# A change to a kernel

A Trainium2 kernel in raw Bass. Each change is traced through the code before it is run; then its result is given, and at the end why.

## The inputs

From the reference program:

~~~python
D_MODEL = 1024
BATCH = 1
SEQ = 1024
DEPTH = 1
DEC_BATCH = 8
DEC_SEQ = 1
PAST_LEN = 256
PAGE_SIZE = 128
HEAD_DIM = 64
DIL_PAIRS = ((128, 1), (512, 4), (2048, 16))
N_DIL = 3
H_G = D_MODEL // 256
N_A_HEADS = N_DIL * H_G
H_B = D_MODEL // 128
A_W = N_A_HEADS * HEAD_DIM
B_W = H_B * HEAD_DIM
N_IN = 3 * A_W + 3 * B_W + 2 * D_MODEL
BLK = 128
Q_BLK = 128
ALIBI_MAX = 8.0
SB_BIAS_INIT = -6.0
N_GROUPS = 4
E_PER = 8
N_EXPERTS = N_GROUPS * E_PER
TOP_K = 2
D_EXPERT = D_MODEL // 2
PLE_DIM = 256
EPS = 1e-6
kernel_name = 'dilated_stickbreak_hmoe_decoder_step'
_drawn_inputs = setup_inputs
def setup_inputs(seed: int = 0) -> dict:
    key = jax.random.key(seed)
    ks = iter(jax.random.split(key, 40))
    nrm = lambda shape, scale: jax.random.normal(next(ks), shape, jnp.float32) * scale
    gain = lambda shape: 1.0 + nrm(shape, 0.02)
    n_pages = PAST_LEN // PAGE_SIZE
    used = DEC_BATCH * n_pages
    n_pool = used + max(1, used // 4)
    page_table = jax.random.permutation(next(ks), n_pool)[:used].reshape(DEC_BATCH, n_pages).astype(jnp.int32)
    return {
        'x_prompt': nrm((BATCH, SEQ, D_MODEL), 1.0),
        'x_sample': nrm((DEC_BATCH, DEC_SEQ, D_MODEL), 1.0),
        'cache_win1': nrm((DEPTH, DEC_BATCH, min(DIL_PAIRS[0][0], PAST_LEN), 2, H_G, HEAD_DIM), 1.0),
        'cache_win2': nrm((DEPTH, DEC_BATCH, min(DIL_PAIRS[1][0], PAST_LEN), 2, H_G, HEAD_DIM), 1.0),
        'cache_win3': nrm((DEPTH, DEC_BATCH, min(DIL_PAIRS[2][0], PAST_LEN), 2, H_G, HEAD_DIM), 1.0),
        'cache_sb': nrm((DEPTH, n_pool, PAGE_SIZE, 2, H_B, HEAD_DIM), 1.0),
        'page_table': page_table,
        'p_prompt': nrm((DEPTH, BATCH, SEQ, PLE_DIM), 1.0),
        'p_sample': nrm((DEPTH, DEC_BATCH, DEC_SEQ, PLE_DIM), 1.0),
        'g_mix': gain((DEPTH, D_MODEL)),
        'w_in': nrm((DEPTH, D_MODEL, N_IN), D_MODEL ** -0.5),
        'w_oa': nrm((DEPTH, H_G * HEAD_DIM, D_MODEL), (H_G * HEAD_DIM) ** -0.5),
        'w_ob': nrm((DEPTH, B_W, D_MODEL), B_W ** -0.5),
        'b_sb': SB_BIAS_INIT + nrm((DEPTH, H_B), 0.5),
        'w_out': nrm((DEPTH, D_MODEL, D_MODEL), D_MODEL ** -0.5),
        'g_moe': gain((DEPTH, D_MODEL)),
        'w_rg': nrm((DEPTH, D_MODEL, N_GROUPS), D_MODEL ** -0.5),
        'b_rg': nrm((DEPTH, N_GROUPS), 0.01),
        'w_re': nrm((DEPTH, D_MODEL, N_GROUPS * E_PER), D_MODEL ** -0.5),
        'b_re': nrm((DEPTH, N_GROUPS * E_PER), 0.01),
        'w_up': nrm((DEPTH, N_EXPERTS, D_MODEL, D_EXPERT), D_MODEL ** -0.5),
        'w_gate': nrm((DEPTH, N_EXPERTS, D_MODEL, D_EXPERT), D_MODEL ** -0.5),
        'w_down': nrm((DEPTH, N_EXPERTS, D_EXPERT, D_MODEL), D_EXPERT ** -0.5),
        'g_ple': gain((DEPTH, D_MODEL)),
        'w_pg': nrm((DEPTH, D_MODEL, D_MODEL), D_MODEL ** -0.5),
        'w_pp': nrm((DEPTH, PLE_DIM, D_MODEL), PLE_DIM ** -0.5),
        'g_final': gain((D_MODEL,)),
    }
def setup_inputs(seed=0):
    import zlib
    import numpy as np
    out = dict(_drawn_inputs(seed))
    spreads = {}
    factors = {'g_mix': 2.838,
     'b_sb': 2.972,
     'b_rg': 24.183,
     'b_re': 13.815,
     'g_ple': 59.159,
     'g_final': 7.838,
     'cache_sb': 8.0,
     'g_moe': 3.97}
    for name, (base, spread) in spreads.items():
        noise = np.random.default_rng([zlib.crc32(name.encode()), seed]).standard_normal(out[name].shape)
        drawn = base * np.exp(spread * noise) if base else spread * noise
        out[name] = __import__('jax').numpy.asarray(drawn.astype(out[name].dtype))
    for name, factor in factors.items():
        out[name] = (out[name] * factor).astype(out[name].dtype)
    return out
~~~

## The kernel

This version passes the check below. Parts that the changes do not touch are left out, as marked.

~~~python
from contextlib import ExitStack
import concourse.bass as bass
from concourse import mybir
F32 = mybir.dt.float32
F32R = mybir.dt.float32r
I32 = mybir.dt.int32
ALU = mybir.AluOpType
ACT = mybir.ActivationFunctionType
AX = mybir.AxisListType.X
P = 128
D = 1024
KD = D // P
SEQ = 1024
DEC = 8
NT = SEQ + DEC
QT = SEQ // P
TT = QT + 1
# ... lines 18 to 42 left out
HALVES = [slice(0, KD // 2), slice(KD // 2, KD)]
NEG = -1.0e30
QUADS, QUAD = 4, 32
# ... lines 46 to 48 left out
def need(eng, sem, value):
    if not isinstance(value, int) or value > 0:
        eng.wait_ge(sem, value)
# ... lines 52 to 69 left out
class Ahead:
    def __init__(self, g, hold, sem):
# ... lines 72 to 74 left out
        HALF = 2 * DEC * GW
# ... lines 76 to 110 left out
def norm_and_project(nc, g, x_of):
    ctx = ExitStack()
    with ctx:
        sb = lambda n, s, d=F32: ctx.enter_context(nc.sbuf_tensor(n, s, d))
        sem = lambda n: ctx.enter_context(nc.semaphore(n))
# ... lines 116 to 142 left out
        gm_in, table, ssq, mean, root, inv, scaled, turned = map(sem, (
# ... lines 144 to 217 left out
        def _(pe):
            def turn(it, b, kept):
                pe.wait_ge(zc_full, it * 2 * NSPLIT + (b + 1) * NSPLIT)
                for n, (t0, m) in enumerate(GROUPS if kept else ()):
                    need(pe, zk_full, it * 4 + (2 * b + n - 1 - 4 * QUERIES))
                    for t in range(t0, t0 + m):
                        last = pe.transpose(tp[n][:, t - t0, :], zc[:, b, t * P:(t + 1) * P], ident[:, :])
                    last.then_inc(tp_full, 1)
                need(pe, tail_read, it * 2 + (b - 1))
                if not (final(it) and b == 1):
                    pe.wait_ge(zc_full, it * 2 * NSPLIT + (b + 1) * NSPLIT + 1)
                pe.transpose(tail[b], zc[:, b, SEQ:NT], ident[:, :]).then_inc(tail_full, 1)
            def chunk_part(b, s, ks):
                t = slice(s * NS, (s + 1) * NS)
# ... lines 232 to 236 left out
            def token_turn(t):
# ... lines 238 to 242 left out
                last.then_inc(turned, 1)
# ... lines 244 to 259 left out
            def step(it, shift, kept):
                if first(it):
                    first_chunks()
                    turn(it, 0, kept)
                    return
                for b in range(2):
# ... lines 266 to 270 left out
                    if b == 1:
                        turn(it, 0, kept)
                    else:
                        turn(it - 1, 1, kept and not opens(it))
            each_pass(pe, step)
            turn(PASSES - 1, 1, True)
        @block.scalar
        def _(act):
# ... lines 279 to 285 left out
            def square(t):
                r = rows(t)
                act.wait_ge(x_in[t % R], 16 * (t // R + 1))
                need(act, ssq, t)
                act.activation(sq[0:r, :], xt[t % R][0:r, :], ACT.Square, accum_out=ss[0:r, t:t + 1]).then_inc(ssq, 1)
            def norm_root(t):
                r = rows(t)
                act.wait_ge(mean, t + 1)
                act.activation(rt[0:r, t:t + 1], rt[0:r, t:t + 1], ACT.Sqrt).then_inc(root, 1)
            act.wait_ge(table, 1)
            act.activation(rstd[:, 0:1], rt[:, 0:1], ACT.Sqrt).then_inc(table, 1)
            for t in range(2):
                square(t)
                norm_root(t)
            for t in range(TT):
                r = rows(t)
                if t + 2 < TT:
                    square(t + 2)
                    norm_root(t + 2)
                act.wait_ge(turned, t + 1)
# ... lines 306 to 329 left out
        def _(dve):
# ... lines 331 to 333 left out
            def norm_mean(t):
                r = rows(t)
                dve.wait_ge(ssq, t + 1)
                if t == 0:
                    dve.wait_ge(table, 2)
                dve.tensor_scalar(rt[0:r, t:t + 1], ss[0:r, t:t + 1], 1.0 / D, EPS, ALU.mult, ALU.add).then_inc(mean, 1)
            def norm_inv(t):
                r = rows(t)
                dve.wait_ge(root, t + 1)
                dve.reciprocal(rstd[0:r, t:t + 1], rt[0:r, t:t + 1]).then_inc(inv, 1)
            def normed(t):
                r = rows(t)
                dve.wait_ge(inv, t + 1)
                need(dve, turned, t - 1)
                dve.scalar_tensor_tensor(out=xn[t % 2][0:r, :], in0=xt[t % R][0:r, :], scalar=rstd[0:r, t:t + 1],
                                         in1=gm[0:r, :], op0=ALU.mult, op1=ALU.mult).then_inc(scaled, 1)
            def low(t):
                r, at = rows(t), slice(t * P, t * P + rows(t))
# ... lines 352 to 354 left out
            norm_mean(0)
            norm_inv(0)
            dve.wait_ge(gm_in, 16)
            for t in range(TT + 1):
                if t < TT:
                    normed(t)
                if t == 0:
                    norm_mean(1)
                    norm_inv(1)
                if t + 2 < TT:
                    norm_mean(t + 2)
                if t >= 1:
                    low(t - 1)
                if t + 2 < TT:
                    norm_inv(t + 2)
# ... lines 370 to 431 left out
def stick_and_gates(nc, g, c0):
    ctx = ExitStack()
    with ctx:
        sb = lambda n, s, d=F32: ctx.enter_context(nc.sbuf_tensor(n, s, d))
        sem = lambda n: ctx.enter_context(nc.semaphore(n))
        ps = lambda n, s: ctx.enter_context(nc.psum_tensor(n, s, F32))
# ... lines 438 to 441 left out
        AB, KB, HALF = 7, 4, 512
# ... lines 443 to 461 left out
        S = ps("s_S", [P, 2, HALF])
# ... lines 463 to 473 left out
        gwh_full, gwl_full, acc_full, gate_full = map(sem, ("s_wh_full", "s_wl_full", "s_acc_full", "s_gate_full"))
# ... lines 475 to 518 left out
        def _(sp):
# ... lines 520 to 532 left out
            for s in range(LAST + 1):
# ... lines 534 to 541 left out
                for c in range(CH):
                    if evict_at[c * NSPLIT + NSPLIT - 1] == s:
                        sp.wait_ge(gate_full, (c + 1) * NSPLIT)
                        sp.dma_start(gT[c0 + c, :, :], gate[:, c % 2, :]).then_inc(g_out[c % 2], 16)
        @block.tensor
        def _(pe):
            def scores(st, c):
# ... lines 549 to 552 left out
                for b in range(2):
                    h = slice(b * HD, (b + 1) * HD)
# ... lines 555 to 557 left out
            def turn(u):
                pe.wait_ge(a_full, u + 1)
                for n, (t0, m) in enumerate(turn_groups(unit(u)[2] + 1)):
                    if first[u] + n >= 2:
                        read, value = read_of(first[u] + n - 2)
                        pe.wait_ge(read, value)
                    for t in range(m):
                        last = pe.transpose(tp[(first[u] + n) % 2][:, t * P:(t + 1) * P],
                                            take[:, u % AB, (t0 + t) * P:(t0 + t + 1) * P], ident[:, :])
                    last.then_inc(tp_full, 1)
            def values(st):
# ... lines 569 to 573 left out
                for t in range(i + 1):
                    for b in range(2):
                        h = slice(b * HD, (b + 1) * HD)
                        last = pe.matmul(O[st % 2][h, 0:P], v[p_ % 2][:, t, h], aT[:, b, t * P:(t + 1) * P],
                                         start=(t == 0), stop=(t == i), skip_group_check=True)
                last.then_inc(o_full, 1)
            def gates(m0, m1):
                for m in range(m0, m1):
                    grp, x = divmod(m, M)
                    c, s = divmod(grp, NSPLIT)
                    t = slice(s * NS, (s + 1) * NS)
                    if x == 0:
                        pe.wait_ge(gwl_full, c + 1)
                        need(pe, gate_full, grp - 1)
                    kk, part = divmod(x, 3)
                    lhs = (gwl, gwh, gwh)[part]
                    rhs = (uh, ul, uh)[part]
                    last = pe.matmul(acc[grp % 2][:, 0:NS], lhs[:, c % 2, kk, :], rhs[:, kk, t], start=(x == 0),
                                     stop=(x == M - 1), skip_group_check=True)
                    if x == M - 1:
                        last.then_inc(acc_full, 1)
            for s in range(LAST + 1):
# ... lines 596 to 601 left out
                if live(s, TURN):
                    turn(s - TURN)
# ... lines 604 to 606 left out
        def _(act):
# ... lines 608 to 611 left out
            def evict(grp):
# ... lines 613 to 618 left out
                act.activation(gate[:, c % 2, s * NS:(s + 1) * NS], acc[grp % 2][:, 0:NS], ACT.Copy).then_inc(gate_full, 1)
            cut(0)
            act.preload_act_table_set("sigmoid_and_others")
            for s in range(LAST + 1):
# ... lines 623 to 630 left out
                if s < U and piece(s // 2, s % 2) > 0:
                    st, c = divmod(s, 2)
                    p_, n = st // QT, piece(st, c)
                    cols = slice(c * HALF, c * HALF + n)
                    if st % QT == 0 and c == 0:
                        act.wait_ge(minus_full, p_ + 1)
                    for b in range(2):
# ... lines 638 to 641 left out
                        act.activation(keep[:, u % KB, cols], S[:, b, 0:n], ACT.Sigmoid, scale=-SCALE,
# ... lines 643 to 645 left out
                        act.activation(take[:, u % AB, cols], S[:, b, 0:n], ACT.Sigmoid, scale=SCALE,
# ... lines 647 to 707 left out
def dilated(nc, g):
    ctx = ExitStack()
    with ctx:
        sb = lambda n, s, d=F32: ctx.enter_context(nc.sbuf_tensor("d_" + n, s, d))
        sem = lambda n: ctx.enter_context(nc.semaphore("d_" + n))
        ps = lambda n, s: ctx.enter_context(nc.psum_tensor("d_" + n, s, F32))
# ... lines 714 to 717 left out
        HALF = SEQ // 2
# ... lines 719 to 733 left out
        def queries(u):
            if u < QT:
                return slice(u * P, (u + 1) * P)
            half, r = divmod(u - QT, STRIDE)
            return slice(half * HALF + r, (half + 1) * HALF, STRIDE)
        def keys(u, x, m):
            if x == 0:
                return slice((u + 1 - m) * P, (u + 1) * P)
            return slice((u - QT) % STRIDE, m * HALF, STRIDE)
# ... lines 743 to 791 left out
        S = [[ps(f"S{n}{b}", [P, 512]) for b in range(2)] for n in range(2)]
# ... lines 793 to 882 left out
        def _(pool):
# ... lines 884 to 898 left out
            for kk in range(CB):
                pool.wait_ge(boh_full, kk + 1)
                pool.tensor_tensor(bol[:, kk, :], obT[:, kk, :], boh[:, kk, :], ALU.subtract).then_inc(bol_full, 1)
# ... lines 902 to 904 left out
        def _(pe):
            def scores(a):
# ... lines 907 to 909 left out
                for x, m in parts(u):
                    if u in (0, QT):
                        pe.wait_ge(qk_in[p_][x], 32)
                    for b in range(2):
                        h = slice(b * HD, (b + 1) * HD)
                        last = pe.matmul(S[a % 2][b][:, c:c + m * P], q[h, x, queries(u)], k[h, x, keys(u, x, m)],
                                         start=True, stop=True, skip_group_check=True)
# ... lines 917 to 919 left out
            def turn(a):
                p_, u = place(a)
                for b in range(2):
                    pe.wait_ge(p_full, 2 * a + b + 1)
                    need(pe, pT_full[b], a)
                    for t in range(width(u) // P):
                        c = START[u] + t * P
                        last = pe.transpose(tp[b][:, t * P:(t + 1) * P], row[:, b, c:c + P], ident[:, :])
                    last.then_inc(tp_full, 1)
# ... lines 929 to 943 left out
            def values(a, at_step):
# ... lines 945 to 956 left out
                for n, (x, t) in enumerate(tiles):
                    for b in range(2):
                        h = slice(b * HD, (b + 1) * HD)
                        last = pe.matmul(O[h, 0:P], v[:, x, t, h], pT[:, a % 2, b, n * P:(n + 1) * P],
                                         start=(n == 0), stop=(n == len(tiles) - 1), skip_group_check=True)
# ... lines 962 to 974 left out
            def other_part(s):
                for m in range(first_m[s], first_m[s] + plan[s]):
                    piece, x = divmod(m, M)
                    c, t = piece // NSPLIT, slice(piece % NSPLIT * NS, (piece % NSPLIT + 1) * NS)
                    kk, n = divmod(x, 3)
# ... lines 980 to 982 left out
                    if piece == 0 and n == 0:
                        pe.wait_ge(bol_full, kk + 1)
                    last = pe.matmul(yacc[:, 0:NS], (wol, woh, woh)[n][:, c % 2, kk, :], (boh, bol, boh)[n][:, kk, t],
                                     start=(x == 0), stop=(x == M - 1), skip_group_check=True)
                    if x == M - 1:
                        last.then_inc(yacc_full, 1)
            for s in range(LAST):
# ... lines 990 to 993 left out
                if s in at_turn:
                    turn(at_turn[s])
# ... lines 996 to 1010 left out
        def _(act):
# ... lines 1012 to 1034 left out
            for kk in range(CB):
                act.activation(boh[:, kk, :], obT[:, kk, :], ACT.Copy).then_inc(boh_full, 1)
# ... lines 1037 to 1146 left out
def decode_and_gates(nc, g, chunks):
    ctx = ExitStack()
    with ctx:
        sb = lambda n, s, d=F32: ctx.enter_context(nc.sbuf_tensor(n, s, d))
        sem = lambda n: ctx.enter_context(nc.semaphore(n))
        ps = lambda n, s: ctx.enter_context(nc.psum_tensor(n, s, F32))
# ... lines 1153 to 1185 left out
        s_pick = small[:, 288:288 + QUADS]
# ... lines 1187 to 1213 left out
        gwh_full, gwl_full, acc_full, gate_full = map(sem, ("g_wh_full", "g_wl_full", "g_acc_full", "g_gate_full"))
# ... lines 1215 to 1237 left out
        def _(pool):
# ... lines 1239 to 1268 left out
            for j in range(QUADS):
                then(pool.affine_select(out=by_head(d_mask, H_G), in_=by_head(d_mask, H_G), compare_op=ALU.not_equal, fill=1.0,
                                        base=-(QUAD + H_G) * j, pattern=[[-QUADS * H_G, DEC // QUADS], [-1, H_G], [0, HD]],
                                        channel_multiplier=1))
            d_pick_v = d_pick.rearrange("p (x j) -> p x j", j=QUADS)
            rows_of = [[-QUADS * H_G, DEC // QUADS], [-(QUAD + H_G), QUADS]]
# ... lines 1275 to 1280 left out
            then(pool.affine_select(out=s_pick, in_=s_pick, compare_op=ALU.is_ge, fill=0.0, base=0, pattern=[[-QUAD, QUADS]],
                                    channel_multiplier=1))
            pool.affine_select(out=s_pick, in_=s_pick, compare_op=ALU.is_ge, fill=0.0, base=QUAD - 1, pattern=[[QUAD, QUADS]],
# ... lines 1284 to 1287 left out
            for j in range(QUADS):
                mask = pool.affine_select(out=by_head(s_mask, H_B), in_=by_head(s_mask, H_B), compare_op=ALU.not_equal, fill=1.0,
                                          base=-(QUAD + H_B) * j, pattern=[[0, 1], [-1, H_B], [0, HD]], channel_multiplier=1)
                if j < QUADS - 1:
# ... lines 1292 to 1383 left out
        def _(act):
# ... lines 1385 to 1393 left out
            def evict(grp):
# ... lines 1395 to 1401 left out
                act.activation(gate[:, c % 2, x * NS:(x + 1) * NS], acc[grp % 3][:, 0:NS], ACT.Copy).then_inc(gate_full, 1)
                if x == NSPLIT - 1:
                    act.wait_ge(gate_full, grp + 1)
# ... lines 1405 to 1433 left out
        def _(pe):
            def gates(grp, between):
                c, x = divmod(grp, NSPLIT)
                t = slice(x * NS, (x + 1) * NS)
                pe.wait_ge(gwl_full, c + 1)
                need(pe, gate_full, grp - 2)
                for kk in range(KD):
                    last = products(pe, acc[grp % 3][:, 0:NS], gwh[:, c % 2, kk, :], gwl[:, c % 2, kk, :], uh[:, kk, t],
                                    ul[:, kk, t], kk == 0, kk == KD - 1)
                    if kk == KD - 1:
                        last.then_inc(acc_full, 1)
                    if between and kk in (KD // 4 - 1, KD - 1):
                        between(kk // 4)
            def dilated_values(half):
                for x in range(2):
                    for j in range(QUADS):
                        last = pe.matmul(o_bank[0][j * QUAD:(j + 1) * QUAD, half * GW:(half + 1) * GW], pT[:, x, :],
                                         V[:, x, half * QUADS + j, :], start=(x == 0), stop=(x == 1), skip_group_check=True,
                                         tile_position=(0, j * QUAD))
                if half == 1:
                    last.then_inc(o_full, 1)
            def stick_values(half):
                if half == 0:
                    pe.wait_ge(d_own_full, 1)
                for x in range(PG):
                    for j in range(QUADS):
                        last = pe.matmul(o_bank[half][j * QUAD:(j + 1) * QUAD, :], aT[:, x, half * QUAD:(half + 1) * QUAD],
                                         PV[:, half * QUADS + j, x, :], start=(x == 0), stop=(x == PG - 1),
                                         skip_group_check=True, tile_position=(0, j * QUAD))
                last.then_inc(o_full, 1)
            def dilated_outputs():
                pe.wait_ge(d_own_full, 1)
                for c in range(2):
                    for half in range(2):
                        at = half * GW + c * P
                        last = pe.matmul(oT_ps[:, c, :], d_own[:, at:at + P], d_pick, start=(half == 0), stop=(half == 1),
                                         skip_group_check=True)
                last.then_inc(oT_full, 1)
            def stick_outputs():
                pe.wait_ge(s_own_full, 2)
                for c in range(CB):
                    for half in range(2):
                        last = pe.matmul(eoT_ps[:, c, half * QUADS:(half + 1) * QUADS], s_own[half][:, c * P:(c + 1) * P],
                                         s_pick, start=True, stop=True, skip_group_check=True)
# ... lines 1478 to 1512 left out
def merge_and_residual(nc, g, x_of):
    ctx = ExitStack()
    with ctx:
        sb = lambda n, s, d=F32: ctx.enter_context(nc.sbuf_tensor(n, s, d))
        sem = lambda n: ctx.enter_context(nc.semaphore(n))
        ps = lambda n, s: ctx.enter_context(nc.psum_tensor(n, s, F32))
        KA, RAW, SLOTS_, XT, BANK, RING = 2, 4, 3, 3, 512, 6
# ... lines 1520 to 1539 left out
        raw = flat2[:, 0:RAW * D].rearrange("p (k n) -> p k n", k=RAW)
# ... lines 1541 to 1566 left out
        wh_full, wl_full, small_in, acc_full, h_full, ssq, mean, root, inv, u2_full, tp_full, u2T_full, lg_full, lg_read, cleared = \
# ... lines 1568 to 1586 left out
        def _(sp):
# ... lines 1588 to 1592 left out
            def load_out(k):
                need(sp, wl_full, k - RAW + 1)
                sp.dma_start(raw[:, k % RAW, :], kp("w_out")[:, k, :]).then_inc(w_in[k % RAW], 16)
# ... lines 1596 to 1630 left out
        def _(pe):
            def group(j):
# ... lines 1633 to 1637 left out
                for i in range(q):
                    cols = slice((c + i) * P, (c + i + 1) * P)
                    for k in range(KA):
                        last = products(pe, bank[j % 2][:, i * n:(i + 1) * n], woh[:, k, cols], wol[:, k, cols],
                                        oh[:, k, t0:t0 + n], ol[:, k, t0:t0 + n], k == 0, k == KA - 1)
                last.then_inc(full, 1)
            def turn(v, half):
                r = rows(at(v))
                if half == 0:
                    pe.wait_ge(u2_full, v + 1)
                need(pe, u2T_full, 2 * v + half)
                for k in range(KD // 2):
                    col = (half * KD // 2 + k) * P
                    last = pe.transpose(tp[:, k, 0:r], u2[0:r, v % 2, col:col + P], ident[0:r, 0:r])
                last.then_inc(tp_full, 1)
# ... lines 1653 to 1663 left out
            for t in range(TT):
# ... lines 1665 to 1667 left out
                for k in range(KD):
# ... lines 1669 to 1672 left out
                    for c in range(2):
                        cols = slice(c * 512, (c + 1) * 512)
                        if t == DEC_AT:
                            pe.matmul(acc[t % 2][0:TWO, cols], both[:, k, :], wh[:, k, cols], start=(k == 0), stop=False,
                                      skip_group_check=True)
                            last = pe.matmul(acc[t % 2][0:r, cols], both[:, k, 0:r], wl[:, k, cols], start=False,
                                             stop=(k == KD - 1), skip_group_check=True)
                        else:
                            last = products(pe, acc[t % 2][0:r, cols], mTh[:, k, col:col + r], mTl[:, k, col:col + r],
                                            wh[:, k, cols], wl[:, k, cols], k == 0, k == KD - 1)
# ... lines 1683 to 1688 left out
                    if k == 5 and t >= 1:
                        turn(t - 1, 0)
                    if k == 7 and t >= 1:
                        turn(t - 1, 1)
            logits(TT - 2)
            for half in range(2):
                turn(TT - 1, half)
            logits(TT - 1)
        @block.scalar
        def _(act):
# ... lines 1699 to 1709 left out
            def high_out(k):
                act.wait_ge(w_in[k % RAW], 16 * (k // RAW + 1))
                act.activation(wh[:, k, :], raw[:, k % RAW, :], ACT.Copy).then_inc(wh_full, 1)
            def square(t):
                r = rows(at(t))
                act.wait_ge(h_full, t + 1)
                act.activation(sq[0:r, :], xt[t % XT][0:r, :], ACT.Square, accum_out=st[0:r, 0, t:t + 1]).then_inc(ssq, 1)
                act.dma_start(g["h_kept"][at(t) * P:at(t) * P + r, :], xt[t % XT][0:r, :]).then_inc(h_out[t % XT], 16)
            def norm_root(t):
                r = rows(at(t))
                act.wait_ge(mean, t + 1)
                act.activation(st[0:r, 1, t:t + 1], st[0:r, 1, t:t + 1], ACT.Sqrt).then_inc(root, 1)
# ... lines 1722 to 1740 left out
            for t in range(TT + 1):
                if t >= 1:
                    square(t - 1)
                for n, j in enumerate(inside.get(t, ())):
# ... lines 1745 to 1747 left out
                    if n == 0 and t >= 1:
                        norm_root(t - 1)
                if t >= 1:
                    if not inside.get(t, ()):
                        norm_root(t - 1)
# ... lines 1753 to 1756 left out
        def _(dve):
            def gated(j):
                _, _, q, _, n = GROUPS[j]
                dve.wait_ge(sig_full, j + 1)
                dve.tensor_tensor(part(j, 1), part(j, 1), part(j, 2), ALU.mult).then_inc(pb_full, 1)
                dve.wait_ge(full, j + 1)
                dve.tensor_tensor(part(j, 0), part(j, 0), bank[j % 2][:, 0:q * n], ALU.mult).then_inc(pa_full, 1)
                dve.wait_ge(pa_full, j + 1)
                dve.wait_ge(pb_full, j + 1)
                dve.tensor_tensor(part(j, 2), part(j, 0), part(j, 1), ALU.add).then_inc(summed, 1)
# ... lines 1767 to 1769 left out
            def low_out(k):
                dve.wait_ge(wh_full, k + 1)
                dve.tensor_tensor(wl[:, k, :], raw[:, k % RAW, :], wh[:, k, :], ALU.subtract).then_inc(wl_full, 1)
# ... lines 1773 to 1780 left out
            def norm_mean(t):
                r = rows(at(t))
                dve.wait_ge(ssq, t + 1)
                dve.tensor_scalar(st[0:r, 1, t:t + 1], st[0:r, 0, t:t + 1], 1.0 / D, EPS, ALU.mult, ALU.add).then_inc(mean, 1)
# ... lines 1785 to 1795 left out
            def turned(v):
                r = rows(at(v))
                need(dve, lg_full, v)
                for half in range(2):
                    dve.wait_ge(tp_full, 2 * v + half + 1)
                    dve.tensor_copy(u2T[:, half * KD // 2:(half + 1) * KD // 2, 0:r], tp[:, :, 0:r]).then_inc(u2T_full, 1)
# ... lines 1802 to 1812 left out
            gated(0)
            low_out(2)
            low(0)
            gated(1)
# ... lines 1817 to 1821 left out
            for t in range(TT + 2):
                if 1 <= t <= TT:
                    added(t - 1)
                for n, j in enumerate(inside.get(t, ())):
                    gated(j)
                    if n == 0 and t >= 1:
                        norm_mean(t - 1)
# ... lines 1829 to 1836 left out
                if 1 <= t <= TT and not inside.get(t, ()):
                    norm_mean(t - 1)
# ... lines 1839 to 1841 left out
                if 1 <= t <= TT:
                    turned(t - 1)
# ... lines 1844 to 1867 left out
def route(nc, g, p_all, p_last):
    ctx = ExitStack()
    with ctx:
        sb = lambda n, s, d=F32: ctx.enter_context(nc.sbuf_tensor("t_" + n, s, d))
        sem = lambda n: ctx.enter_context(nc.semaphore("t_" + n))
# ... lines 1873 to 2000 left out
        def _(pe):
            def turn(t):
                r = rows(t)
                if t == 0:
                    pe.wait_ge(p_in, 32)
                need(pe, pT_full, t - 1)
                for k in range(KP):
                    last = pe.transpose(tpp[t % 2][:, k, 0:r], pt[0:r, t, k * P:(k + 1) * P], g["ident"][0:r, 0:r])
                last.then_inc(tpp_full, 1)
            def product(t):
# ... lines 2011 to 2013 left out
                if t + 2 < TT:
                    turn(t + 2)
                pe.wait_ge(pTl_full, t + 1)
                need(pe, pps_full, t - 1)
                for c in range(2):
                    cols = slice(c * 512, (c + 1) * 512)
                    for k in range(KP):
                        last = products(pe, pp[t % 2][0:r, cols], pTh[:, t % 2, k, 0:r], pTl[:, t % 2, k, 0:r],
                                        wpph[:, k, cols], wppl[:, k, cols], k == 0, k == KP - 1)
# ... lines 2023 to 2030 left out
            turn(0)
            turn(1)
# ... lines 2033 to 2129 left out
def experts(nc, g):
    ctx = ExitStack()
    with ctx:
        sb = lambda n, s, d=F32: ctx.enter_context(nc.sbuf_tensor("x_" + n, s, d))
        sem = lambda n: ctx.enter_context(nc.semaphore("x_" + n))
        ps = lambda n, s: ctx.enter_context(nc.psum_tensor("x_" + n, s, F32))
# ... lines 2136 to 2210 left out
        def _(pe):
            def turn(new, b, it):
                pe.wait_ge(x_in[b], it * 16 + 16)
                by_k = x[:, b, :].rearrange("t (p k) -> t k p", k=KD)
                need(pe, xl_full, new)
                for k in range(KD):
                    last = pe.transpose(tpx[:, k, :], by_k[:, k, :], ident[:, :])
                last.then_inc(tpx_full, 1)
# ... lines 2219 to 2239 left out
            def down(n, b, it):
                pe.wait_ge(hl_full, n + 1)
                need(pe, y_read, n * 2)
                for k in range(KF):
                    pe.wait_ge(dl_full, n * KF + (k + 1))
                    for c in range(2):
                        cols = slice(c * 512, (c + 1) * 512)
                        last = products(pe, Y[c][:, :], hh[:, k, :], hl[:, k, :], wdh[:, k, cols], wdl[:, k, cols],
                                        k == 0, k == KF - 1)
                last.then_inc(d_used, 1)
            def step(it, j):
# ... lines 2251 to 2257 left out
                turn(it * 2 + j, j, it)
# ... lines 2259 to 2326 left out
        def _(dve):
# ... lines 2328 to 2334 left out
            def gated(n):
                dve.wait_ge(sg_full, n + 1)
                need(dve, hm_full, n)
                dve.tensor_tensor(gs[:, :], sg[:, :], G[:, :], ALU.mult).then_inc(gs_full, 1)
# ... lines 2339 to 2352 left out
            def step(it, j):
# ... lines 2354 to 2357 left out
                if one:
                    gated(one[0])
# ... lines 2360 to 2368 left out
            def end(np_):
                last = np_ * 2 - 1
                low_down(last - 1, 0)
                gated(last)
# ... lines 2373 to 2409 left out
def finish(nc, g, y_of):
    ctx = ExitStack()
    with ctx:
        sb = lambda n, s, d=F32: ctx.enter_context(nc.sbuf_tensor("f_" + n, s, d))
        sem = lambda n: ctx.enter_context(nc.semaphore("f_" + n))
        ps = lambda n, s: ctx.enter_context(nc.psum_tensor("f_" + n, s, F32))
        C = D // 2
# ... lines 2417 to 2430 left out
        raw = (g["x_wg"], g["x_wu"])
        uT8 = sb("uT8", [P, KD, DEC])
# ... lines 2433 to 2436 left out
        gate8 = ps("gate8", [P, D])
        quads = sem("quads")
        gp_in, gf_in, ssq, mean, root, inv, tp_full, uT_full, uTh_full, uTl_full, \
            gate_full, sig_full, mix, h_full, ssq2, mean2, \
            root2, inv2, yo_full = map(sem, (
                "gp_in", "gf_in", "ssq", "mean", "root", "inv", "tp_full", "uT_full", "uTh_full",
                "uTl_full", "gate_full", "sig_full", "mix", "h_full", "ssq2", "mean2", "root2", "inv2", "yo_full"))
# ... lines 2444 to 2461 left out
            for t in range(2, TT):
                load_h(t)
            for v in range(TT):
                sp.wait_ge(yo_full, v + 1)
                sp.dma_start(y_of(at(v)), yo[0:rows(at(v)), v % 2, :]).then_inc(y_out[v % 2], 16)
                if v + 2 < TT:
                    load_pps(v + 2)
            for b in range(2):
                sp.wait_ge(y_out[b], 16 * len(range(b, TT, 2)))
        @block.gpsimd
        def _(pool):
            np_ = pool.value_load(g["meta_row"][0:1, 2:3], min_val=0, max_val=(MAXBLK + 1) // 2 - MINPAIR) + MINPAIR
            for b in range(2):
                pool.wait_ge(g["x_y_out"][b], np_ * 16)
                pool.sem_inc(rows_landed, 1)
            pool.wait_ge(rows_landed, 2)
            for t in range(TT):
                need(pool, mix, 2 * (t - 1))
                for c in range(2):
                    pool.dma_start(y2[0:rows(at(t)), t % 2, c, :], ys[c * NT + at(t) * P:c * NT + at(t) * P + rows(at(t)), :])\
                        .then_inc(y_in[t % 2], 16)
        @block.tensor
        def _(pe):
            def turn(t):
                r = rows(at(t))
                pe.wait_ge(mix, 2 * t + 2)
                need(pe, uT_full, t)
                by_k = h[:, at(t), :].rearrange("t (p k) -> t k p", k=KD)
# ... lines 2490 to 2508 stand in the diff
                for k in range(KD):
                    last = products(pe, gate[0:r, cols], uTh[:, v % 2, k, 0:r], uTl[:, v % 2, k, 0:r],
# ... lines 2511 to 2517 stand in the diff
                gated_half(v, 1)
        @block.scalar
        def _(act):
# ... lines 2521 to 2527 stand in the diff
                act.wait_ge(mean, t + 1)
                act.activation(st[0:r, 1, t:t + 1], st[0:r, 1, t:t + 1], ACT.Sqrt).then_inc(root, 1)
            def high_parts(t):
                r = rows(at(t))
                need(act, gate_full, 2 * (t - 1))
                act.wait_ge(uT_full, t + 1)
                act.activation(uTh[:, t % 2, :, 0:r], uT[:, :, 0:r], ACT.Copy).then_inc(uTh_full, 1)
            def gate_out(v, c):
                r = rows(at(v))
                if c == 0:
                    act.wait_ge(inv, v + 1)
                    need(act, h_full, 2 * (v - 1) - 1)
                act.wait_ge(gate_full, 2 * v + c + 1)
                act.activation(sig[0:r, v % 2, c * C:(c + 1) * C], gate[0:r, c * C:(c + 1) * C], ACT.Sigmoid,
                               scale=st[0:r, 2, v:v + 1]).then_inc(sig_full, 1)
            def last_square(v):
# ... lines 2544 to 2550 stand in the diff
                    for c in range(2):
                        act.wait_ge(h_full, 2 * v + 2 * c + 2)
                        act.activation(sq[0:r, c * C:(c + 1) * C], h[0:r, at(v), c * C:(c + 1) * C], ACT.Square,
                                       accum_out=st[0:r, 3 + 3 * c, v:v + 1]).then_inc(ssq2, 1)
            def last_root(v):
                r = rows(at(v))
# ... lines 2557 to 2584 stand in the diff
                r = rows(at(t))
                dve.wait_ge(hs_in[t], 16)
                dve.wait_ge(y_in[t % 2], 32 * (t // 2 + 1))
                for c in range(2):
                    dve.scalar_tensor_tensor(out=h[0:r, at(t), :], in0=y2[0:r, t % 2, c, :], scalar=wt[0:r, c, at(t):at(t) + 1],
                                             in1=h[0:r, at(t), :], op0=ALU.mult, op1=ALU.add).then_inc(mix, 1)
                    dve.wait_ge(mix, 2 * t + c + 1)
            def norm_mean(t):
                r = rows(at(t))
                dve.wait_ge(ssq, t + 1)
                dve.tensor_scalar(st[0:r, 1, t:t + 1], st[0:r, 0, t:t + 1], 1.0 / D, EPS, ALU.mult,
                                  ALU.add).then_inc(mean, 1)
            def norm_inv(t):
                r = rows(at(t))
                dve.wait_ge(root, t + 1)
                dve.reciprocal(st[0:r, 2, t:t + 1], st[0:r, 1, t:t + 1]).then_inc(inv, 1)
            def turned(t):
                r = rows(at(t))
                dve.wait_ge(tp_full, t + 1)
                need(dve, uTl_full, t - 1)
                dve.tensor_tensor(uT8[:, :, :] if t == 0 else uT[:, :, 0:r], tp[:, :, 0:r], gp[:, :].unsqueeze(2).to_broadcast([P, KD, r]),
                                  ALU.mult).then_inc(uT_full, 1)
            def low_parts(t):
                r = rows(at(t))
                dve.wait_ge(uTh_full, t)
                dve.tensor_tensor(uTl[:, t % 2, :, 0:r], uT[:, :, 0:r], uTh[:, t % 2, :, 0:r], ALU.subtract)\
                    .then_inc(uTl_full, 1)
            def gated(v):
                r = rows(at(v))
                if v == TT - 1:
                    return last_gated(v)
                dve.wait_ge(sig_full, 2 * v + 2)
                dve.wait_ge(pps_in[v % 2], 16 * (v // 2 + 1))
                need(dve, y_out[v % 2], 16 * (v // 2))
                dve.tensor_tensor(yo[0:r, v % 2, :], sig[0:r, v % 2, :], pps[0:r, v % 2, :], ALU.mult)\
                    .then_inc(h_full, 1)
                dve.wait_ge(h_full, 2 * v + 1)
                dve.tensor_tensor(h[0:r, at(v), :], h[0:r, at(v), :], yo[0:r, v % 2, :], ALU.add).then_inc(h_full, 1)
            def last_gated(v):
                r = rows(at(v))
                dve.wait_ge(pps_in[v % 2], 16 * (v // 2 + 1))
                dve.wait_ge(y_out[v % 2], 16 * (v // 2))
                for c in range(2):
                    cols = slice(c * C, (c + 1) * C)
                    dve.wait_ge(sig_full, 2 * v + c + 1)
                    dve.tensor_tensor(yo[0:r, v % 2, cols], sig[0:r, v % 2, cols], pps[0:r, v % 2, cols], ALU.mult)\
                        .then_inc(h_full, 1)
                    dve.wait_ge(h_full, 2 * v + 2 * c + 1)
                    dve.tensor_tensor(h[0:r, at(v), cols], h[0:r, at(v), cols], yo[0:r, v % 2, cols], ALU.add).then_inc(h_full, 1)
            def last_mean(v):
                r = rows(at(v))
                if v == TT - 1:
                    dve.wait_ge(ssq2, v + 2)
                    dve.tensor_tensor(st[0:r, 3, v:v + 1], st[0:r, 3, v:v + 1], st[0:r, 6, v:v + 1], ALU.add).then_inc(halves, 1)
                    dve.wait_ge(halves, 1)
                dve.wait_ge(ssq2, v + 1)
                dve.tensor_scalar(st[0:r, 4, v:v + 1], st[0:r, 3, v:v + 1], 1.0 / D, EPS, ALU.mult,
                                  ALU.add).then_inc(mean2, 1)
            def last_norm(v):
                r = rows(at(v))
                dve.wait_ge(root2, v + 1)
                dve.reciprocal(st[0:r, 5, v:v + 1], st[0:r, 4, v:v + 1]).then_inc(inv2, 1)
                dve.wait_ge(inv2, v + 1)
# ... lines 2648 to 2680 stand in the diff
        def dram(n, s, d=F32):
            return nc.dram_tensor(n, s, d, kind="Internal").ap()
        def sb(n, s, d=F32):
            return ctx.enter_context(nc.sbuf_tensor(n, s, d))
        weights = ExitStack()
        def held(n, s, d=F32):
            return weights.enter_context(nc.sbuf_tensor(n, s, d))
        g = dict(g)
        g["zT"] = dram("zT", (CHUNKS, P, NT))
        g["ztok"] = dram("ztok", (NT, QKV))
        g["gT"] = nc.dram_tensor("gT", (2 * KD, P, NT), F32, kind="Internal").ap()
        g["xs"] = nc.dram_tensor("xs", (NT, D), F32, kind="Internal").ap()
        g["ys"] = nc.dram_tensor("ys", (ASG, D), F32, kind="Internal").ap()
        g["h_kept"] = dram("h_kept", (NT, D))
        g["ybT"] = dram("ybT", (KD, P, NT))
        g["pp_kept"] = dram("pp_kept", (NT, D))
        g["maxes"] = dram("maxes", (H_G // 2, 4, 2, SEQ))
        g["meta"] = nc.dram_tensor("meta", (P, 4), I32, kind="Internal").ap()
        g["ident"] = sb("ident", [P, P])
        g["ident_set"] = ctx.enter_context(nc.semaphore("ident_set"))
        g["pool_dma"] = [ctx.enter_context(nc.semaphore("pool_dma_" + n)) for n in (
            "ztok_out0", "ztok_out1", "rows_moved", "y_out0", "y_out1", "y_in0", "y_in1")]
        opening = {"qkv_in": [ctx.enter_context(nc.semaphore(f"s_qkv_in{j}")) for j in range(2)],
                   "gw_in": ctx.enter_context(nc.semaphore("s_g_w_in"))}
        for n in ("decode_out", "stick_out"):
            g[n] = [ctx.enter_context(nc.semaphore(f"{n}{j}")) for j in range(2)]
        g["kept"] = ctx.enter_context(nc.semaphore("kept"))
        g["logit"] = sb("logit", [P, TT, NR])
        g["from_token"], g["to_row"] = sb("from_token", [P, NB], I32), sb("to_row", [P, NB], I32)
# ... lines 2710 to 2801 left out
~~~

## The check

Each version is built for the chip and then run in the instruction-level simulator with its race detector on. The run must end, and the outputs must be finite and agree with the reference within bounds. A version can fail by a data race, a semaphore race, a deadlock, NaN or inf, wrong values, a read of memory that it has not written, or a refusal by the build. The simulator fills memory that was never written with NaN and refuses most reads of bytes that still belong to an earlier tile. The race detector takes semaphore waits and drains, with what follows from them, as order. Queue order serves between TensorE's matmuls and transposes, except in the row-tile case below; on another engine it does not order a compute instruction's write after an earlier compute instruction's read, whatever the distance. It also counts as data races, when nothing orders them, two engines on one PSUM bank and 32-partition quadrant, reads included; two matmuls from different row tiles of one tiling mode into one bank and quadrant; and two Pool instructions in which different Q7 cores both read or both write the same 16 partitions, the cores being counted from each operand's start partition. A wait on an engine's compute instruction covers its earlier compute instructions. Most reads of SBUF or PSUM bytes last written under another tensor's name are refused, padding included.

## Change 1, to the kernel above

~~~diff
--- before.py
+++ after.py
@@ -2490,19 +2490,20 @@
                 for k in range(KD):
                     last = pe.transpose(tp[:, k, 0:r], by_k[0:r, k, :], ident[0:r, 0:r])
                 last.then_inc(tp_full, 1)
+            def decode_half(c):
+                cols = slice(c * C, (c + 1) * C)
+                if c == 0:
+                    pe.wait_ge(uT_full, 1)
+                for kk in range(KD // QUADS):
+                    for j in range(QUADS):
+                        k = j * (KD // QUADS) + kk
+                        last = pe.matmul(gate8[j * QUAD:j * QUAD + DEC, cols], uT8[:, k, :], raw[c][:, k, :],
+                                         start=(kk == 0), stop=(kk == KD // QUADS - 1), skip_group_check=True,
+                                         tile_position=(0, j * QUAD))
+                last.then_inc(gate_full, 1)
             def gated_half(v, c):
                 r = rows(at(v))
                 cols = slice(c * C, (c + 1) * C)
-                if v == 0:
-                    pe.wait_ge(uT_full, 1)
-                    for kk in range(KD // QUADS):
-                        for j in range(QUADS):
-                            k = j * (KD // QUADS) + kk
-                            last = pe.matmul(gate8[j * QUAD:j * QUAD + DEC, cols], uT8[:, k, :], raw[c][:, k, :],
-                                             start=(kk == 0), stop=(kk == KD // QUADS - 1), skip_group_check=True,
-                                             tile_position=(0, j * QUAD))
-                    last.then_inc(gate_full, 1)
-                    return
                 if v >= 2:
                     pe.wait_ge(sig_full, (v - 1) * 2 + c + 1)
                 pe.wait_ge(uTl_full, v)
@@ -2511,7 +2512,10 @@
                                     wpgh[c][:, k, :], wpgl[c][:, k, :], k == 0, k == KD - 1)
                 last.then_inc(gate_full, 1)
             turn(0)
-            for v in range(TT):
+            turn(1)
+            for c in range(2):
+                decode_half(c)
+            for v in range(1, TT):
                 gated_half(v, 0)
                 if v + 1 < TT:
                     turn(v + 1)
@@ -2521,7 +2525,8 @@
             def square(t):
                 r = rows(at(t))
                 act.wait_ge(mix, 2 * t + 2)
-                need(act, ssq2, t - 1)
+                need(act, ssq, t)
+                need(act, ssq2, t - 3)
                 act.activation(sq[0:r, :], h[0:r, at(t), :], ACT.Square, accum_out=st[0:r, 0, t:t + 1]).then_inc(ssq, 1)
             def norm_root(t):
                 r = rows(at(t))
@@ -2544,7 +2549,8 @@
                 r = rows(at(v))
                 if v < TT - 1:
                     act.wait_ge(h_full, 2 * v + 2)
-                    act.wait_ge(ssq, v + 2)
+                    act.wait_ge(ssq, min(TT, v + 4))
+                    need(act, ssq2, v)
                     act.activation(sq[0:r, :], h[0:r, at(v), :], ACT.Square, accum_out=st[0:r, 3, v:v + 1]).then_inc(ssq2, 1)
                 else:
                     act.activation(st[0:r, 1, v:v + 1], st[0:r, 1, v:v + 1], ACT.Sqrt)
@@ -2557,28 +2563,33 @@
                 act.wait_ge(mean2, v + 1)
                 act.activation(st[0:r, 4, v:v + 1], st[0:r, 4, v:v + 1], ACT.Sqrt).then_inc(root2, 1)
             square(0)
+            square(1)
+            high_parts(1)
             norm_root(0)
-            square(1)
             norm_root(1)
-            high_parts(1)
             act.wait_ge(gate_full, 2)
             act.activation(near8, gate8[0:DEC, :], ACT.Copy).then_inc(quads, 1)
+            square(2)
+            norm_root(2)
             act.wait_ge(inv, 1)
             act.wait_ge(quads, QUADS)
             act.activation(sig[0:DEC, 0, :], near8, ACT.Sigmoid, scale=st[0:DEC, 2, 0:1]).then_inc(sig_full, 2)
-            for v in range(1, TT + 1):
+            for v in range(1, TT - 1):
+                gate_out(v, 0)
+                high_parts(v + 1)
+                if v + 2 < TT:
+                    square(v + 2)
+                gate_out(v, 1)
                 last_square(v - 1)
-                if v + 1 < TT:
-                    square(v + 1)
+                if v + 2 < TT:
+                    norm_root(v + 2)
                 last_root(v - 1)
-                if v + 1 < TT:
-                    norm_root(v + 1)
-                if v < TT:
-                    gate_out(v, 0)
-                if v + 1 < TT:
-                    high_parts(v + 1)
-                if v < TT:
-                    gate_out(v, 1)
+            last_square(TT - 2)
+            last_root(TT - 2)
+            for c in range(2):
+                gate_out(TT - 1, c)
+            last_square(TT - 1)
+            last_root(TT - 1)
         @block.vector
         def _(dve):
             def mixed(t):
@@ -2648,33 +2659,38 @@
                 dve.scalar_tensor_tensor(out=yo[0:r, v % 2, :], in0=h[0:r, at(v), :], scalar=st[0:r, 5, v:v + 1],
                                          in1=gf[0:r, :], op0=ALU.mult, op1=ALU.mult).then_inc(yo_full, 1)
             mixed(0)
+            mixed(1)
             dve.wait_ge(gp_in, 16)
             turned(0)
+            turned(1)
             norm_mean(0)
+            norm_mean(1)
+            low_parts(1)
             norm_inv(0)
-            mixed(1)
-            norm_mean(1)
             norm_inv(1)
-            turned(1)
-            low_parts(1)
+            mixed(2)
             for j in range(1, QUADS):
                 dve.wait_ge(quads, j)
                 dve.tensor_tensor(near8, near8, gate8[j * QUAD:j * QUAD + DEC, :], ALU.add).then_inc(quads, 1)
-            mixed(2)
+            norm_mean(2)
+            norm_inv(2)
             dve.wait_ge(gf_in, 16)
-            for v in range(1, TT + 1):
+            for v in range(1, TT - 1):
+                turned(v + 1)
+                low_parts(v + 1)
+                if v + 2 < TT:
+                    mixed(v + 2)
                 gated(v - 1)
-                if 1 < v < TT - 1:
-                    mixed(v + 1)
+                if v + 2 < TT:
+                    norm_mean(v + 2)
                 last_mean(v - 1)
-                if v + 1 < TT:
-                    norm_mean(v + 1)
+                if v + 2 < TT:
+                    norm_inv(v + 2)
                 last_norm(v - 1)
-                if v + 1 < TT:
-                    norm_inv(v + 1)
-                if v + 1 < TT:
-                    turned(v + 1)
-                    low_parts(v + 1)
+            for v in range(TT - 2, TT):
+                gated(v)
+                last_mean(v)
+                last_norm(v)
 def build(nc, g):
     ctx = ExitStack()
     with ctx:
~~~

### Trace

1. Hunks in order:
   - PE: the `v == 0` branch becomes `decode_half(c)` (gate8, uT8, raw, gate_full). `turn(1)` (tp, tp_full) moves ahead of it, and the loop runs v = 1..8.
   - ACT `square`: waits become ssq t and ssq2 t-3 (buffer sq).
   - ACT `last_square`: waits become ssq min(9, v+4) and ssq2 v.
   - ACT schedule: `square(1)` and `high_parts(1)` move up, `square(2)` and `norm_root(2)` sit between the near8 copy and its Sigmoid, and the loop runs 1..7 with a tail.
   - DVE schedule: mixed, turned, norm_mean and norm_inv run further ahead, with a tail for v = 7, 8.
   - No buffer, shape or semaphore is new.

2. Opening on PE. `turn(0)` waits mix 2, then tp_full = 1. `turn(1)` waits mix 4 and uT_full 1. DVE runs mixed(0) and mixed(1) (mix = 4), then `turned(0)` on tp_full 1, which writes uT8 and gives uT_full = 1. tp is therefore read before `turn(1)` overwrites it. `turned(1)` waits tp_full 2, needs uTl_full 0, writes uT and gives uT_full = 2. No cycle: Pool issues t = 0 and t = 1 with `need(pool, mix, 2 * (t - 1))` at 0 or less.

3. Does the decode product lose a wait? Both halves follow `pe.wait_ge(uT_full, 1)`, issued once at c == 0, and gate_full ends at 2 as before. Each j is its own column tile in its own quadrant, with start at kk = 0. The row tile is the same for all, and transposes go to tp, not gate8. Removing the branch removes only that wait, which is restated. raw had no other printed PE wait before, so nothing there is weakened.

4. Opening on ACT and DVE.
   - ACT: square(0) gives ssq 1. square(1) waits mix 4 and ssq 1, giving ssq 2. high_parts(1) waits uT_full 2, giving uTh_full 1. norm_root(0) waits mean 1.
   - DVE after turned(1): norm_mean(0) and (1) wait ssq 1 and 2. low_parts(1) waits uTh_full 1, giving uTl_full 1. norm_inv(0) and (1) wait root 1 and 2. Then mixed(2) gives mix 6.
   - ACT then waits gate_full 2 and copies near8 (quads 1). square(2) waits mix 6 and ssq 2. norm_root(2) waits mean 3.
   - DVE does its three adds (quads 4), norm_mean(2) on ssq 3, norm_inv(2) on root 3.

   Could norm_root(2) hold up the adds? They need only quads 1, signalled earlier, so mean 3 arrives. ACT then passes inv 1 and quads 4, and sig_full = 2.

5. near8 is now live across square(2), which writes sq. If near8 were a view of sq, the sum would be destroyed. Both definitions are in left-out lines, and no printed line shows sharing. This cannot be decided from the text and stays a residual risk. Moving mixed(2) ahead of the adds touches only h and mix. y2[0] is released for t = 4 at mix 6, and it was already released before the Sigmoid had to finish.

6. Loop, v = 1.
   - PE: gated_half(1,0) waits uTl_full 1. turn(2) waits mix 6, uT_full 2. gated_half(1,1) gives gate_full 4.
   - ACT: gate_out(1,0) waits inv 2, gate_full 3. high_parts(2) needs gate_full 2, uT_full 3. square(3) waits mix 8, ssq 3. gate_out(1,1) gives sig_full 4. last_square(0) waits h_full 2, ssq 4. norm_root(3) waits mean 4. last_root(0) waits mean2 1.
   - DVE: turned(2) waits tp_full 3, uTl_full 1. low_parts(2) waits uTh_full 2. mixed(3) gives mix 8. gated(0) waits sig_full 2, giving h_full 2. norm_mean(3) waits ssq 4. last_mean(0) waits ssq2 1. norm_inv(3) waits root 4. last_norm(0) waits root2 1.

   Every wait is met by something earlier in the other queue's list. ACT's last_square(0) precedes its norm_root(3), while DVE's gated(0) precedes norm_mean(3), so they alternate without crossing.

7. Loop, v = 4. ACT square(6) needs ssq 6 and ssq2 3. The previous sq writer is last_square(2), whose ssq2 is 3, so the write is ordered. last_square(3) waits ssq min(9, 7) = 7, exactly square(6), and ssq2 3. A ssq wait of v+4 matches the squares issued, neither short nor unreachable. gate_out(4,0) needs h_full 5, which is gated(2)'s read of sig[0]; DVE issues it in trip 3. gated_half(4,c) waits sig_full 7 or 8, freeing the gate bank, and uTl_full 4.

8. Rotating buffers. turned(t) overwrites uT after uTl_full t-1, and low_parts(t-1) had itself waited for uTh_full t-1, so both readers are done. high_parts(t) needs gate_full 2(t-1), freeing uTh[t % 2]. low_parts(t) inherits that through uTh_full t, freeing uTl. Can gated(v) rewrite h before square(v) or turn(v) has read it? sig_full 2v+2 covers ACT's earlier square(v), and the gate_full behind it covers turn(v). For v = 0, sig_full 2 follows square(0) and the gate_full 2 wait. Closed. y2 slot t % 2 is refilled only at mix 2(t-1), after mixed(t-2).

9. Tail.
   - Trip 7: turned(8), low_parts(8), no mixed, gated(6), last_mean(6), last_norm(6). ACT: gate_out(7,0), high_parts(8), gate_out(7,1), last_square(6) with ssq 9, last_root(6).
   - All nine squares exist (square(8) in trip 6). norm_inv(8) also fell in trip 6, giving inv 9.
   - After the loop ACT does last_square(7) on h_full 16 and ssq2 7, then last_root(7). DVE gated(7) waits sig_full 16, already given, then last_mean(7) on ssq2 8.
   - gate_out(8,0) waits inv 9, h_full 13, gate_full 17. PE's gated_half(8,c) waits sig_full 15 and 16, uTl_full 8. gated(8) takes sig_full 17 and 18, and y_out[0] 64 from the stores of v = 0, 2, 4, 6.

10. last_square(8) has no ssq2 wait before rewriting sq. Is it ordered after last_square(7)? It waits h_full 18. That comes from last_gated(8), issued after DVE's `dve.wait_ge(ssq2, v + 1)` = 8, so yes. Its dummy Sqrt on st[.., 1, 8] comes after gate_out(8,0)'s inv 9 wait, hence after norm_inv(8)'s read. ssq2 reaches 10 for last_mean(8). For v up to 7 the yo rewrite by last_norm(v) follows ssq2 v+1, which implies h_full 2v+2, the add that read yo; for v = 8 it follows ssq2 10, which implies h_full 20, the second of the two adds that read yo.

11. Weighing. Counts match from first trip to last, no wait cycle appears, and each reused buffer has a closing wait. Arithmetic and operands are unchanged. The riskiest new access is square(t)'s write of sq two tiles ahead, closed by `need(act, ssq2, t - 3)` together with `need(act, ssq, t)`. The unseen placement of near8 is the remaining doubt. The forecast is a pass.

Verdict before the run: it passes the check (chance of passing: 88 in 100).

### Result

The version passed the check. It also gave the right result on a Trainium2 chip.

## Why change 1 passed

A near version failed with a data race:

~~~text
RaceCondition: Single-core race (core 0)
WRITE(x_x) without proper synchronization with prior op WRITE(x_x) which is Activation instruction #1243, but this WRITE is only synchronized with Activation instructions through #1242.
Prior Instruction I-13779 : ACT Activation wait:S[f_mix]>=2 out=[dt.float32@x_x_set:[[2048, 8], [1, 1024]], dt.float32@f_st_set:[[63, 8], [1, 1]]] in=[dt.float32@u2_set+8192:[[9216, 8], [1, 1024]], 0, 1, 0] func=ActivationFunctionType.Square  update:S[f_ssq]++1
[cut]
~~~

From that version to this one:

~~~diff
--- before.py
+++ after.py
@@ -2526,4 +2526,5 @@
                 r = rows(at(t))
                 act.wait_ge(mix, 2 * t + 2)
+                need(act, ssq, t)
                 need(act, ssq2, t - 3)
                 act.activation(sq[0:r, :], h[0:r, at(t), :], ACT.Square, accum_out=st[0:r, 0, t:t + 1]).then_inc(ssq, 1)
@@ -2550,4 +2551,5 @@
                     act.wait_ge(h_full, 2 * v + 2)
                     act.wait_ge(ssq, min(TT, v + 4))
+                    need(act, ssq2, v)
                     act.activation(sq[0:r, :], h[0:r, at(v), :], ACT.Square, accum_out=st[0:r, 3, v:v + 1]).then_inc(ssq2, 1)
                 else:
~~~

The place most easily broken is the new opening on ACT: `square(0)` is followed directly by `square(1)`, and both write `sq`. Before the change `norm_root(0)` stood between them. Its `act.wait_ge(mean, t + 1)` waits for mean 1, which DVE gives only after ssq 1, so square(0) had finished.

With that separator gone, `need(act, ssq, t)` supplies the order: square(1) waits for ssq 1. At t = 1 `need(act, ssq2, t - 3)` emits nothing, and mix 4 says nothing about ACT.

The near version lacks that line. Its message names the earlier write: a Square waiting `S[f_mix]>=2` and giving `f_ssq`, which is square(0). Its first output, on x_x, is `sq`. The later write is cut from the message; it is likely square(1), the next Square, synchronized only through #1242 while the earlier one is #1243.

For t of 2 and more, a preceding `norm_root(t - 1)` already implies ssq t. The second added line, `need(act, ssq2, v)`, is likewise implied: from v = 1 on, `last_root(v - 1)` waits for mean2 v, which follows ssq2 v. A version without only that line was not run.

The rule comes from the check's text: off TensorE, order needs waits or drains. Here both accesses are writes.

The trace in hindsight. Step 4 decided it with "square(1) waits mix 4 and ssq 1", and step 11 names `need(act, ssq, t)` as the closing line. The steps do not single out square(0) against square(1), the one pair for which that line is indispensable. Step 7 tests square(6) against last_square(2) at ssq2 3, which recounts correctly.



Step 5 rested on left-out lines, the placement of near8. The simulator's pass settles for the check that square(2) does not spoil it, and the right result on the chip agrees.

To carry over. When a schedule change on ACT removes an instruction whose wait indirectly ordered two writes of one scratch buffer, check that the first adjacent pair is still ordered by a completion wait, direct or implied, or by an explicit drain, especially where a `need` with a small index emits no wait.
